# A change to a kernel

A Trainium2 kernel in raw Bass. Each change is traced through the code before it is run; then its result is given, and at the end why.

## The inputs

From the reference program:

~~~python
D_MODEL = 2048
BATCH = 1
SEQ = 512
DEPTH = 1
DEC_BATCH = 8
DEC_SEQ = 1
PAST_LEN = 4096
PAGE_SIZE = 128
D_HG = D_MODEL // 2
D_NSA = D_MODEL - D_HG
HG_DK = 128
HG_DV = 128
HG_HEADS = D_HG // HG_DK
HG_CHUNK = 32
NSA_DH = 64
NSA_HEADS = D_NSA // NSA_DH
NSA_KV_HEADS = 4
NSA_GROUP = NSA_HEADS // NSA_KV_HEADS
KV_DIM = NSA_KV_HEADS * NSA_DH
CMP_L = 32
CMP_D = 16
CMP_R = CMP_L // CMP_D
CMP_HID = 2 * NSA_DH
SLC_L = 64
N_SEL = 16
WINDOW = 512
SLC_QBLK = 16
WIN_QBLK = 128
D_IN = 4 * D_HG + 2 * D_NSA + 6 * KV_DIM + 3 * NSA_HEADS
ALPHA = (2.0 * DEPTH) ** 0.25
BETA = (8.0 * DEPTH) ** -0.25
LN_EPS = 1e-5
RMS_EPS = 1e-6
FORCED_SCORE = 1e4
kernel_name = 'hymba_hgrn2_nsa_decode_step'
_drawn_inputs = setup_inputs
def setup_inputs(seed: int = 0) -> dict:
    key = jax.random.key(seed)
    ks = jax.random.split(key, 16)
    nrm = jax.random.normal
    f32 = jnp.float32
    n_pages = PAST_LEN // PAGE_SIZE
    n_pool = (DEC_BATCH * n_pages * 5) // 4
    win_buf = min(WINDOW, PAST_LEN)
    x_prompt = nrm(ks[0], (BATCH, SEQ, D_MODEL), f32)
    x_sample = nrm(ks[1], (DEC_BATCH, DEC_SEQ, D_MODEL), f32)
    cache_kv = nrm(ks[2], (DEPTH, n_pool, PAGE_SIZE, 4, NSA_KV_HEADS, NSA_DH), f32)
    cache_win = nrm(ks[3], (DEPTH, DEC_BATCH, win_buf, 2, NSA_KV_HEADS, NSA_DH), f32)
    state_hgrn = 0.5 * nrm(ks[4], (DEPTH, DEC_BATCH, HG_HEADS, HG_DK, HG_DV), f32)
    page_table = jax.random.permutation(ks[5], n_pool)[:DEC_BATCH * n_pages].reshape(DEC_BATCH, n_pages).astype(jnp.int32)
    w_in = nrm(ks[6], (DEPTH, D_MODEL, D_IN), f32) * D_MODEL ** -0.5
    hg_lb = nrm(ks[7], (DEPTH + 1, D_HG), f32)
    hg_norm_g = 1.0 + 0.02 * nrm(ks[8], (DEPTH, D_HG), f32)
    cmp_w1 = nrm(ks[9], (DEPTH, 2, CMP_L, NSA_DH, CMP_HID), f32) * (CMP_L * NSA_DH) ** -0.5
    cmp_w2 = nrm(ks[10], (DEPTH, 2, CMP_HID, NSA_DH), f32) * CMP_HID ** -0.5
    cmp_pe = 0.5 * nrm(ks[11], (DEPTH, 2, CMP_L, NSA_DH), f32)
    w_out = nrm(ks[12], (DEPTH, D_MODEL, D_MODEL), f32) * (BETA * D_MODEL ** -0.5)
    ln_g = 1.0 + 0.02 * nrm(ks[13], (DEPTH, D_MODEL), f32)
    ln_b = 0.02 * nrm(ks[14], (DEPTH, D_MODEL), f32)
    return {'x_prompt': x_prompt, 'x_sample': x_sample, 'cache_kv': cache_kv, 'cache_win': cache_win,
            'state_hgrn': state_hgrn, 'page_table': page_table, 'w_in': w_in, 'hg_lb': hg_lb,
            'hg_norm_g': hg_norm_g, 'cmp_w1': cmp_w1, 'cmp_w2': cmp_w2, 'cmp_pe': cmp_pe,
            'w_out': w_out, 'ln_g': ln_g, 'ln_b': ln_b}
def setup_inputs(seed=0):
    import zlib
    import numpy as np
    out = dict(_drawn_inputs(seed))
    spreads = {}
    factors = {'cache_kv': 7.487, 'hg_norm_g': 8.0, 'ln_g': 2.755, 'ln_b': 2.788}
    for name, (base, spread) in spreads.items():
        noise = np.random.default_rng([zlib.crc32(name.encode()), seed]).standard_normal(out[name].shape)
        drawn = base * np.exp(spread * noise) if base else spread * noise
        out[name] = jnp.asarray(drawn.astype(out[name].dtype))
    for name, factor in factors.items():
        out[name] = (out[name] * factor).astype(out[name].dtype)
    return out
~~~

## The kernel

This version passes the check below. Parts that the changes do not touch are left out, as marked.

~~~python
from contextlib import ExitStack
import numpy as np
import concourse.bass as bass
from concourse import mybir
F32 = mybir.dt.float32
I32 = mybir.dt.int32
U32 = mybir.dt.uint32
ALU = mybir.AluOpType
ACT = mybir.ActivationFunctionType
AX_X = mybir.AxisListType.X
P = 128
D = 2048
KT = D // P
SEQ = 512
NB = 8
# ... lines 16 to 19 left out
KVH, G, DH = 4, 4, 64
CL, CD = 32, 16
SL = 64
NSEL = 16
PAST, PAGE, NPAGE = 4096, 128, 32
# ... lines 25 to 48 left out
C_FOLD = C_BD + 8
C_SEL = C_FOLD + 16
C_EPS = C_SEL + 40
# ... lines 52 to 56 left out
def _constants():
# ... lines 58 to 63 left out
    for h in range(KVH):
# ... lines 65 to 67 left out
        c[G * h + np.arange(G), C_SEL + a + np.arange(G)] = 1.0
# ... lines 69 to 103 left out
class Leads:
    def __init__(self, *sems):
        self.sems = sems
    def give(self, eng):
        for s in self.sems:
            eng.sem_inc(s, 1)
    def after(self, eng, s, n):
        eng.wait_ge(s, n + any(s is x for x in self.sems))
def hgrn_phase(nc, io, keep):
    const, masks, oT = keep["const"], keep["masks"], keep["oT"]
    cst = lambda a, n: const[:, a:a + n]
    ident, ones = cst(C_ID, P), cst(C_ONE, P)
    with ExitStack() as ctx:
        sb = lambda name, shape, dt=F32: ctx.enter_context(nc.sbuf_tensor(name, shape, dt))
        ps = lambda name, shape: ctx.enter_context(nc.psum_tensor(name, shape, F32))
# ... lines 119 to 128 left out
        logf, A = sb("logf", [P, SEQ]), sb("A", [P, SEQ])
# ... lines 130 to 161 left out
        after = leads.after
# ... lines 163 to 167 left out
        def _(sp):
# ... lines 169 to 176 left out
            sp.dma_start(const[:], io["const"]).then_inc(par_in, 16)
# ... lines 178 to 219 left out
        def _(pe):
            def project(h, j, first, end):
# ... lines 222 to 228 left out
                for k in range(first, end):
# ... lines 230 to 236 left out
                if end == KT:
# ... lines 238 to 333 left out
        def _(act):
            def empty(h, j, free=None):
                after(act, proj, 4 * h + j + 1)
                if free:
                    after(act, *free)
                nc.scalar.activation(raw[j][:].rearrange("p (a t) -> p a t", a=2), pj[j % 2][:, :, 0:TH],
                                     ACT.Copy).then_inc(evac, 1)
            def keep_strip(j):
                after(act, proj, 4 * HG + j + 1)
                nc.scalar.activation(keep["old"][:, j].rearrange("p (a t) -> p a t", a=2), pj[j % 2][:, :, 0:TH],
                                     ACT.Copy).then_inc(evac, 1)
            def first(h):
# ... lines 346 to 355 left out
                nc.scalar.activation(EA[:], A[:], ACT.Exp)
# ... lines 357 to 360 left out
            def values(h):
                after(act, v_t, h + 1)
                nc.scalar.activation(Vn[:], pM[:], ACT.Copy).then_inc(v_e, 1)
# ... lines 364 to 370 left out
            def decayed(h):
                after(act, kd_t, h + 1)
                nc.scalar.activation(kdn[:], pM[:], ACT.Copy).then_inc(kd_e, 1)
            def norm(h):
                after(act, ms, h + 1)
                nc.scalar.activation(rs[:, 0:SEQ].rearrange("p (a b) -> p a b", a=4), lev[:, 0:4, :], ACT.Ln,
                                     scale=1.0 / P, bias=const[:, C_EPS:C_EPS + 1]).then_inc(lnm, 1)
                nc.scalar.activation(rs[:, SEQ:T], lev[:, 4, 0:NB], ACT.Ln,
                                     scale=1.0 / P, bias=const[:, C_EPS:C_EPS + 1]).then_inc(lnm, 1)
# ... lines 380 to 383 left out
            for j in range(4):
                empty(0, j)
            with act.Fori(0, HG - 1) as i:
                first(i)
                empty(i + 1, 0)
# ... lines 389 to 391 left out
                empty(i + 1, 1, (s_t, i + 1))
                take_values(i)
                empty(i + 1, 2, (o_p, i + 1))
                norm(i)
                empty(i + 1, 3, (gg_r, i + 1))
# ... lines 397 to 408 left out
        def _(v):
# ... lines 410 to 426 left out
            def gates(h):
# ... lines 428 to 434 left out
                nc.vector.tensor_tensor_scan(A[:], masks[:, L_RST:L_RST + SEQ], logf[:], 0.0,
                                             ALU.mult, ALU.add).then_inc(scan, 1)
                after(v, scan, h + 1)
                A4, kd4 = (t[:].rearrange("p (c t) -> p c t", c=NQT) for t in (A, kd))
                nc.vector.tensor_tensor(kd4, A4[:, :, P - 1:P].to_broadcast([P, NQT, P]), A4,
                                        ALU.subtract).then_inc(dlast, 1)
                for n, L in enumerate(LEVELS):
                    a, x = halves(A[:], L), halves(X[n][:], L)
# ... lines 443 to 511 left out
class Chain:
    def __init__(self, eng, sem, i, n, plain=None):
        self.eng, self.sem, self.start, self.n, self.k, self.plain = eng, sem, i * n, n, 0, plain
    def __call__(self, instruction, before_plain=False):
        instruction.then_inc(self.sem, 1)
        self.k += 1
        self.eng.wait_ge(self.sem, self.start + self.k)
        if before_plain:
            self.plain(self.eng)
    def end(self):
        assert self.k == self.n, self.k
def need(eng, sem, n):
    if n > 0:
        eng.wait_ge(sem, n)
def middle_phase(nc, io, keep):
    const, oT, gS, qS, ngS = (keep[n] for n in ("const", "oT", "gS", "qS", "ngS"))
    xT, w = keep["xT"], keep["w"]
    w1, w2v, hb = keep["w1"], keep["w2v"], keep["hb"]
    ident = const[:, C_ID:C_ID + P]
# ... lines 531 to 552 left out
    with ExitStack() as ctx:
        sb = lambda name, shape, dt=F32: ctx.enter_context(nc.sbuf_tensor(name, shape, dt))
        ps = lambda name, shape: ctx.enter_context(nc.psum_tensor(name, shape, F32))
# ... lines 556 to 623 left out
        def _(sp):
# ... lines 625 to 627 left out
            def load(s):
                need(sp, proj, s - 1)
# ... lines 630 to 647 left out
        def _(pe):
            def project(s, a, b):
                if a == 0:
                    need(pe, w_in[s % 2], 16 * (s // 2 - 2))
                    need(pe, evac, before(s) + 1)
# ... lines 653 to 664 left out
            def turn(s):
                pe.wait_ge(evac, s + 1)
                need(pe, copied, s - 1)
                src, out = home(s), (pT, pO)[s % 2]
                for c in range(NQT):
                    mm = nc.tensor.transpose(out[:, c * P:(c + 1) * P], src[:, c * P:(c + 1) * P], ident)
                if s < NKV:
                    need(pe, new_c, s // 4)
                    mm = nc.tensor.transpose(pS[1][0:NB, 0, (s % 4) * P:(s % 4 + 1) * P], src[:, SEQ:T], ident)
                mm.then_inc(turned, 1)
# ... lines 675 to 696 left out
            def scores(U):
# ... lines 698 to 704 left out
                need(pe, p_e, U - 1)
# ... lines 706 to 717 left out
            def turn_weights(U, par):
# ... lines 719 to 726 left out
                if par == 0:
                    need(pe, pe_v, U)
# ... lines 729 to 736 left out
            def values(U):
# ... lines 738 to 741 left out
                if br is None:
                    need(pe, fin, i)
# ... lines 744 to 759 left out
            for k in range(3):
                turn(k)
            for s in range(4, HEAD):
                if s > 4:
                    project(s, 0, KT // 2)
                turn(s - 1)
# ... lines 766 to 788 left out
        def _(act):
            def empty(s):
                act.wait_ge(proj, s + 1)
                for i in range(2, STEPS):
                    if s == q_strip(i):
                        act.wait_ge(s_p, NU * (i - 1))
                    if s == ng_strip(i):
                        act.wait_ge(fin, i - 1)
                nc.scalar.activation(home(s).rearrange("p (a t) -> p a t", a=2), bank(s)[:, :, 0:TH],
                                     ACT.Copy).then_inc(evac, 1)
            def gates():
# ... lines 800 to 802 left out
                for n in range(3):
                    nc.scalar.activation(gS[0:16, n, :], bgT[32 * n:32 * n + 16, SEQ:T], ACT.Sigmoid)
# ... lines 805 to 810 left out
            def exps(U):
# ... lines 812 to 816 left out
                need(act, pt, 2 * (U - 2))
                out, src = spans(Pb[U % 3], brs, qt), spans(pS[U % 2], brs, qt)
                for par in range(2):
                    for r in range(len(brs)):
                        k = par * len(brs) + r
                        ins = nc.scalar.activation(out[:, par, r], src[:, par, r], ACT.Exp,
                                                   bias=nm[U % 2][:, k:k + 1], scale=SCALE,
                                                   accum_out=den[U % 2][:, k:k + 1])
                ins.then_inc(p_e, 1)
            def empty_weights(U):
                i, hp, g, brs, qt = unit(U)
                act.wait_ge(pt, 2 * U + 1)
                need(act, pv, 3 * (i - 1) + (0 if brs is None else brs[-1] + 1) + 1)
                if brs is None:
                    nc.scalar.activation(PTc[:, 0, :], pT[:, 0:P], ACT.Copy).then_inc(pe_a, 1)
                else:
                    nc.scalar.activation(blocks(brs, 0, qt), pT[:, 0:len(brs) * (qt + 1) * P].rearrange(
                        "p (r c n) -> p r c n", r=len(brs), n=P), ACT.Copy).then_inc(pe_a, 1)
            def bend(i):
                act.wait_ge(evac, ng_strip(i) + 1)
                need(act, ng_r, i)
                nc.scalar.activation(th[:], ng[i % 2][:], ACT.Tanh, scale=0.5).then_inc(th_r, 1)
            act.sem_inc(evac, 4)
            for s in range(4, HEAD):
# ... lines 841 to 843 left out
                empty(s)
            gates()
            for t in range(SLOTS):
# ... lines 847 to 851 left out
                if b == KT:
                    empty(s)
# ... lines 854 to 857 left out
        def _(pool):
# ... lines 859 to 873 left out
            def scale(U):
                i, hp, g, brs, qt = unit(U)
                pool.wait_ge(rd_r, U + 1)
                for par in range(2):
                    if brs is None:
                        ins = nc.gpsimd.tensor_tensor(cs[:, par], cs[:, par],
                                                      crd[:, par, :].unsqueeze(2).to_broadcast([P, NQT, 32]), ALU.mult)
                    else:
                        for r in range(len(brs)):
                            p, k = spans(Pb[U % 3], brs, qt)[:, par, r], par * len(brs) + r
                            ins = nc.gpsimd.tensor_scalar(p, p, rd[U % 4][:, k:k + 1], None, ALU.mult)
                    ins.then_inc(sc_r, 1)
# ... lines 886 to 901 left out
        def _(v):
# ... lines 903 to 930 left out
            def top(U):
# ... lines 932 to 934 left out
                if brs is None:
                    need(v, pt, 2 * (U - NU + 1))
# ... lines 937 to 947 left out
                R = len(brs)
                row = spans(pS[b], brs, qt)
                diag = row[:, :, :, qt * P:(qt + 1) * P]
                V.tensor_tensor(diag, diag, const[:, C_CAUS:C_CAUS + P].unsqueeze(1).unsqueeze(1).to_broadcast(
                    [P, 2, R, P]), ALU.add).then_inc(m_d, 1)
                v.wait_ge(m_d, U + 1)
                V.tensor_reduce(mx[b][:, 0:2 * R].rearrange("p (a r) -> p a r", a=2), row, AX_X, ALU.max).then_inc(m_x, 1)
                v.wait_ge(m_x, U + 1)
                V.tensor_scalar(nm[b][:, 0:2 * R], mx[b][:, 0:2 * R], -SCALE, None, ALU.mult).then_inc(nm_r, 1)
            def weigh(U):
# ... lines 958 to 960 left out
                if brs is None:
                    for par in range(2):
                        ins = V.tensor_tensor(cs[:, par], cs[:, par], cm, ALU.mult)
                    ins.then_inc(c_w, 1)
# ... lines 965 to 974 left out
                R = len(brs)
                r = rd[U % 4][:, 0:2 * R]
                V.reciprocal(r, den[U % 2][:, 0:2 * R]).then_inc(rd_a, 1)
# ... lines 978 to 981 left out
                if U >= OWN:
                    v.wait_ge(rd_r, U + 1)
                    for par in range(2):
                        for n in range(R):
                            p, k = spans(Pb[U % 3], brs, qt)[:, par, n], par * R + n
                            ins = V.tensor_scalar(p, p, r[:, k:k + 1], None, ALU.mult)
                        ins.then_inc(sc_v, 1)
            def empty_weights(U):
                i, hp, g, brs, qt = unit(U)
                v.wait_ge(pt, 2 * U + 2)
                need(v, pv, 3 * (i - 1) + (0 if brs is None else brs[-1] + 1) + 1)
# ... lines 993 to 1011 left out
            for s in range(NKV):
                copy_rows(s)
                if s == 2:
                    v.wait_ge(pag_t, 1)
                    V.tensor_scalar(pagf, pS[1][:, 1, 400:400 + NB], 2.0 * PAGE, const[:, C_SUB:C_SUB + 1],
                                    ALU.mult, ALU.add).then_inc(pag_f, 1)
                    v.wait_ge(pag_f, 1)
                    for a in range(2):
                        ins = V.scalar_tensor_tensor(
                            row[:].rearrange("p (b a) r -> p a b r", a=2)[:, a],
                            const[:, C_SLOT + a * CD:C_SLOT + (a + 1) * CD].unsqueeze(1).to_broadcast([P, NB, CD]),
                            2.0, pagf.unsqueeze(2).to_broadcast([P, NB, CD]), ALU.mult, ALU.add)
                    ins.then_inc(row_r, 1)
# ... lines 1025 to 1048 left out
def decode_output_phase(nc, io, keep):
    const, oT, gS, qS, ngS = (keep[n] for n in ("const", "oT", "gS", "qS", "ngS"))
    w1, w2v, hb = (keep[n] for n in ("w1", "w2v", "hb"))
    R, RS = KVH * G, 32 + 2 * G
    NSLC = (NSEL - 1) * SL + 1
    NT = NSEL // 2
# ... lines 1055 to 1058 left out
    ident = const[:, C_ID:C_ID + P]
    cache = io["cache"]
    with ExitStack() as ctx:
        sb = lambda name, shape, dt=F32: ctx.enter_context(nc.sbuf_tensor(name, shape, dt))
        ps = lambda name, shape: ctx.enter_context(nc.psum_tensor(name, shape, F32))
# ... lines 1064 to 1066 left out
        Or, D1, D2 = (big[:, a:a + 4] for a in (0, 4, 8))
# ... lines 1068 to 1078 left out
        pg, pn = sb("pg", [RS, NT * P]), sb("pn", [RS, 260])
        pw = pg[:, 0:WIN]
        PTc, PTg, PTw = sb("PTcd", [P, 2, R]), sb("PTg", [P, NT, R]), sb("PTw", [P, WIN // P, R])
        col = sb("col", [RS, 16])
        gP = sb("gP", [RS, 2, NB])
        acc, om = [sb(f"acc{n}", [R, KVH * DH]) for n in range(2)], sb("om", [P, KVH * DH])
        pc = om[0:RS]
        i4, i16 = sb("i4", [RS, NBLK]), sb("i16", [RS, NBLK])
# ... lines 1087 to 1094 left out
        tb = [ps(f"dtb{n}", [P, 512]) for n in range(2)]
        pH = [ps(f"dpH{n}", [P, 512]) for n in range(3)]
# ... lines 1097 to 1111 left out
        gp, gp_r, ps_r, pw_r = sem("gp"), sem("gp_r"), sem("ps_r"), sem("pw_r")
        x_in = [[sem(f"x_in0_{n}") for n in range(4)], keep["x_in1"]]
        ws_r, diff_r, prod = sem("ws_r"), sem("diff_r"), sem("prod")
# ... lines 1115 to 1117 left out
        tr, ev = [sem("tr0"), sem("tr1")], [sem("ev0"), sem("ev1")]
        k2, k2_e = sem("k2"), sem("k2_e")
        init, bchain, cchain = (sem(n) for n in ("init", "bchain", "cchain"))
        q_r, cs, nm_c, e_c, pn_r, ptc_e, pv_c, acc_r = (
            sem(n) for n in ("q_r", "cs", "nm_c", "e_c", "pn_r", "ptc_e", "pv_c", "acc_r"))
        imp_r, imp, sc_r, rhs_r, ix, gi_r = (sem(n) for n in ("imp_r", "imp", "sc_r", "rhs_r", "ix", "gi_r"))
        ss, nm_s, e_s, sw, nm_w, e_w = (sem(n) for n in ("ss", "nm_s", "e_s", "sw", "nm_w", "e_w"))
        pts_e, ptw_e, pv_s, pv_w, om_r, c_done = (sem(n) for n in ("pts_e", "ptw_e", "pv_s", "pv_w", "om_r", "c_done"))
        wo_in = [[sem(f"wo_in{n}_{a}") for a in range(4)] for n in range(2)]
        z_in, gb_in, y_out = sem("z_in"), sem("gb_in"), sem("y_out")
        mm_r, yp_r, yq_r, ys_r, add_r, adds_r = (sem(n) for n in ("mm", "yp", "yq", "ys", "add", "adds"))
        st_r, mv_r, ln_r, rs_r, cg_r, z_r = (sem(n) for n in ("st", "mv", "lnv", "rs", "cg", "z"))
        block = ctx.enter_context(nc.Block())
        AT = {
            ("second", 0): 27, ("second", 1): 29, "queries": 25, "scores": 31, "weights": 34, "turned": 36,
            "sums": 37, "first": 38, "values": 39, "slots": 40, "bases": 41, "rows": 45,
            ("second", 2): 51, ("second", 3): 53, "fetch0": 54, "keys0": 55, "mix": 56, "acc": 57,
            "fetch1": 63, "keys1": 64, "fetch2": 70, "keys2": 71, "fetch3": 80, "keys3": 81,
            "SCORES": 94, "SCALE": 96, "TURNED": 98, "VALUES": 100, "NEWEST0": 106, "NEWEST1": 108,
            "WSCORES": 109, "WSCALE": 113, "WTURNED": 115, "WVALUES": 116, "SUM": 117, "DONE": 122,
        }
        LAST = {
            "SCORES": 83, "SCALE": 85, "TURNED": 87, "VALUES": 89, "NEWEST0": 90, "NEWEST1": 91,
            "WSCORES": 93, "WSCALE": 95, "WTURNED": 97, "WVALUES": 98, "SUM": 99, "DONE": 103,
        }
        pieces = {}
        for b in range(NB):
            for key, t in (AT | (LAST if b == NB - 1 else {})).items():
                t += 3 * CD * b
                t = t if t < 3 * NSTEP else 3 * NSTEP + 2 * (t - 3 * NSTEP)
# ... lines 1148 to 1157 stand in the diff
        TURNS = {"turned", *QUARTERS, "NEWEST0", "NEWEST1", "TURNED", "WTURNED", "DONE"}
        def unit(t):
            s, n = divmod(t, 3)
            if s % 2 == 1 and n == 2:
                Q, u = (s + 3) // 2, 0
            elif s % 2 == 0:
                Q, u = s // 2 + 1, n + 1
            else:
# ... lines 1166 to 1177 stand in the diff
                put(pieces[t], n)
                used[n] = 2 * t + 3
        def program(eng, do):
            for s in range(NSTEP):
                for n in range(3):
                    do["product"](s, n)
                    then = unit(3 * s + n)
                    if then:
                        do["turn"](*then)
                    name, which = pieces.get(3 * s + n, (None, None))
                    if name in do:
                        do[name](which)
            for u in range(KT * TILES):
                i, k = divmod(u, KT)
                do["output"](i, k)
                name, which = pieces.get(3 * NSTEP + u, (None, None))
                if name in do:
                    do[name](which)
                if k == KT - 1:
                    do["end"](i)
        @block.sync
        def _(sp):
            sp.dma_start(pages, io["pages"].to_broadcast([KVH, NB * NPAGE])).then_inc(pages_in, 16)
            def window(b):
                need(sp, pv_w, b)
                need(sp, w_out, 16 * b)
                win = lambda a, n: io["win"][b, 1 + 4 * a:1 + 4 * (a + n)].rearrange("(p t) e -> p t e", p=n)
# ... lines 1205 to 1213 left out
            def weights(i):
                n, c = loads[i]
                for a in range(4):
                    if i < 2:
                        bank, k = place[NSTEP // 2 - 4 + a, 1 + 2 * n]
                        sp.wait_ge(tr[bank], k + 1)
# ... lines 1220 to 1224 left out
            sp.wait_ge(prod, NSTEP)
# ... lines 1226 to 1251 left out
        def _(pool):
# ... lines 1253 to 1258 left out
            def rows(b, q, par):
                if b:
                    bank, k = place[NJ * b - 4 + q, 3 - 2 * par]
                    pool.wait_ge(tr[bank], k + 1)
# ... lines 1263 to 1291 left out
        def _(pe):
            def free(key):
                bank, k = place[key]
                need(pe, ev[bank], emptied[key][0])
                return bank
            def turn(Q, u):
                m, q = divmod(Q, 4)
                b, kind = divmod(m, 2)
                par, a = UNITS[u]
                if kind == 0 and a == 0:
                    pe.wait_ge(x_in[par][q], 64 * (b + 1))
                bank = free((Q, u))
                for i in range(4):
                    r, hp = 4 * q + 2 * (i // 2) + a, i % 2
                    mm = nc.tensor.transpose(tb[bank][:, i * P:(i + 1) * P],
                                             X[par][:, r, (2 * kind + hp) * P:(2 * kind + hp + 1) * P], ident)
                mm.then_inc(tr[bank], 1)
            def product(s, n):
# ... lines 1310 to 1316 left out
                if n == 0:
                    turned_in((s // 2, 1))
                    if j == 0:
                        need(pe, kept, m)
                else:
                    pe.wait_ge(diff_r, 2 * s + n)
                    if j == 0:
                        need(pe, added, 2 * m - 2 + n)
                left = (ws[:, kind, j], w1[:, kind, j], w1[:, kind, NJ + j])[n]
                right = (Or, D1, D2)[n][:, s % 4]
                mm = nc.tensor.matmul(pH[n][:], left, right, start=(j == 0), stop=(j == NJ - 1))
                if n == 2:
                    mm.then_inc(prod, 1)
                elif j == NJ - 1:
                    mm.then_inc(full[n], 1)
            def output(i, k):
# ... lines 1333 to 1342 left out
                mm = nc.tensor.matmul(pH[i % 2][:], oT[:, k, t * P:(t + 1) * P], wo[c % 2][:, k, :],
# ... lines 1344 to 1346 left out
            def output_rows(i):
# ... lines 1348 to 1350 left out
                need(pe, yq_r, i - 1)
# ... lines 1352 to 1356 left out
            def second(which):
# ... lines 1358 to 1360 left out
                need(pe, k2_e, 2 * m + par)
                if par == 0:
                    need(pe, (acc_r, sc_r)[kind], b + kind)
                if kind == 0:
                    for hd in range(2):
                        mm = nc.tensor.matmul(pK[hd * DH:(hd + 1) * DH, 0:2 * HSUB], w2v[:, 0, :],
                                              hs[par].rearrange("p (a b) n -> p a b n", b=2)[:, :, hd, :],
# ... lines 1368 to 1378 left out
            def scores(b):
                pe.wait_ge(k2_e, 4 * b + 2)
                pe.wait_ge(q_r, b + 1)
                need(pe, gi_r, b)
                scores_of(b, pK[:, 256:512], kcT, NCMP).then_inc(cs, 1)
            def turned(b):
                pe.wait_ge(pn_r, b + 1)
                bank = free(("turned", b))
                for nt in range(2):
                    n = HSUB - nt
                    mm = nc.tensor.transpose(tb[bank][0:n, nt * 64:nt * 64 + RS], pn[:, 1 + nt:2 * HSUB:2],
                                             ident[0:RS, 0:RS])
                mm.then_inc(tr[bank], 1)
            def sums(b):
                pe.wait_ge(imp_r, b + 1)
                nc.tensor.matmul(pK[0:KVH, 0:NBLK], const[0:RS, C_GRP:C_GRP + KVH], i16[:],
                                 start=True, stop=True).then_inc(imp, 1)
            def mix(b):
                pe.wait_ge(ptc_e, b + 1)
                pe.wait_ge(k2_e, 4 * b + 4)
                for nt in range(2):
                    n = HSUB - nt
                    mm = nc.tensor.matmul(pK[0:R, 0:256], PTc[0:n, nt, :], vc[0:n, nt, :],
                                          start=(nt == 0), stop=(nt == 1))
                mm.then_inc(pv_c, 1)
            def rows(b):
                pe.wait_ge(rhs_r, b + 1)
                for a in range(2):
                    mm = nc.tensor.matmul(pK[:, 256:256 + KVH * NT], const[0:KVH, C_HALF + a * P:C_HALF + (a + 1) * P],
                                          rhs[:, a].rearrange("p h t -> p (h t)"), start=(a == 0), stop=(a == 1))
                mm.then_inc(ix, 1)
            def keys(q):
                def do(b):
                    pe.wait_ge(k_c, 4 * b + q + 1)
                    bank = free((QUARTERS[q], b))
                    for hp in range(2):
                        for t in range(2):
                            n = SL if 2 * q + t == NT - 1 else P
                            j = 2 * hp + t
                            mm = nc.tensor.transpose(tb[bank][:, j * P:j * P + n],
                                                     Kc[0:n, t, 2 * hp:2 * hp + 2, :].rearrange("p h d -> p (h d)"),
                                                     ident[0:n, 0:n])
                    mm.then_inc(tr[bank], 1)
                return do
            def turned_in(key):
                bank, k = place[key]
                pe.wait_ge(ev[bank], emptied[key][1])
            def chosen_scores(b):
                turned_in((QUARTERS[3], b))
                pe.wait_ge(kn_r, b + 1)
                need(pe, e_w, b)
                need(pe, om_r, b)
                scores_of(b, pS, KgT, 512)
                scores_of(b, pS, KgT, NSLC - 512, 512).then_inc(ss, 1)
            def newest(b, hp):
# ... lines 1434 to 1436 left out
                for j in range(4):
                    mm = nc.tensor.transpose(tb[bank][:, j * P:(j + 1) * P], Wt[:, j, hp * P:(hp + 1) * P], ident)
                mm.then_inc(tr[bank], 1)
# ... lines 1440 to 1444 left out
            def chosen_turned(b):
                pe.wait_ge(ps_r, b + 1)
                bank = free(("TURNED", b))
                for t in range(NT):
                    n = min(P, NSLC - t * P)
                    mm = nc.tensor.transpose(tb[bank][0:n, t * 64:t * 64 + RS], pg[:, t * P:t * P + n],
                                             ident[0:RS, 0:RS])
                mm.then_inc(tr[bank], 1)
            def chosen_values(b):
                pe.wait_ge(pts_e, b + 1)
                pe.wait_ge(v_r, 4 * b + 4)
                pe.wait_ge(new_in, 16 * b + 16)
                need(pe, om_r, b)
                for t in range(NT):
                    n = min(P, NSLC - t * P)
                    q = t % 4
                    mm = nc.tensor.matmul(pO[32 * q:32 * q + R, 0:256], PTg[0:n, t, :],
                                          Vg[0:n, t].rearrange("p h d -> p (h d)"), start=(t < 4), stop=False)
                mm.then_inc(pv_s, 1)
            def newest_turned(b):
                pe.wait_ge(pw_r, b + 1)
                bank = free(("WTURNED", b))
                for t in range(WIN // P):
                    mm = nc.tensor.transpose(tb[bank][:, t * 64:t * 64 + RS], pw[:, t * P:(t + 1) * P],
                                             ident[0:RS, 0:RS])
                mm.then_inc(tr[bank], 1)
            def newest_values(b):
                pe.wait_ge(ptw_e, b + 1)
                for t in range(WIN // P):
                    mm = nc.tensor.matmul(pO[32 * t:32 * t + R, 0:256], PTw[:, t, :], Wt[:, t, 256:512],
                                          start=False, stop=True)
                mm.then_inc(pv_w, 1)
            def done(b):
                pe.wait_ge(om_r, b + 1)
                bank = free(("DONE", b))
                for hp in range(2):
# ... lines 1481 to 1491 stand in the diff
                "turned": turned, "sums": sums, "mix": mix, "rows": rows,
                **{QUARTERS[q]: keys(q) for q in range(4)}, "SCORES": chosen_scores, "NEWEST0": lambda b: newest(b, 0),
                "NEWEST1": lambda b: newest(b, 1), "WSCORES": newest_scores, "TURNED": chosen_turned,
                "VALUES": chosen_values, "WTURNED": newest_turned, "WVALUES": newest_values, "DONE": done})
            pe.wait_ge(c_done, 4 * NB)
            for i in range(TILES, 4 * NQT):
                if i == 3 * NQT:
                    output_rows(0)
                if i == 3 * NQT + 2:
                    output_rows(1)
                if i == 3 * NQT + 3:
                    output_rows(2)
# ... lines 1504 to 1509 stand in the diff
            if free_of:
                eng.wait_ge(*free_of)
            src = tb[bank][:, 0:m] if m == WIN else tb[bank][:].rearrange("p (a n) -> p a n", a=2)[:, :, 0:m]
            nc.vector.tensor_copy(dst, src).then_inc(ev[bank], 1)
        def key_pieces(eng):
            def chosen(q):
                a, m = q * 2 * P, 2 * P if q < 3 else P + SL
                return lambda b: empty_keys(eng, (QUARTERS[q], b), KgT[:, :, a:a + m], m,
                                            ((ss, sw)[q // 2], b) if b else None)
            def newest(hp):
                return lambda b: empty_keys(eng, (f"NEWEST{hp}", b), KwT[:, hp, :], WIN, (ss, b + 1))
            return {**{QUARTERS[q]: chosen(q) for q in range(4)}, **{f"NEWEST{hp}": newest(hp) for hp in range(2)}}
        @block.scalar
# ... lines 1523 to 1539 stand in the diff
                A(hs[1].rearrange("p a n -> p (a n)"), pH[0][:], ACT.Copy).then_inc(kept, 1)
            def bend(m, par):
                act.wait_ge(added, 2 * m + par + 1)
                need(act, hs_r, 2 * m + par)
                if keyed[0]:
                    bank, k = place[keyed[0]]
                    act.wait_ge(tr[bank], k + 1)
                A(sg, hs[par].rearrange("p a n -> p (a n)"), ACT.Sigmoid,
                  bias=hb[:, m % 2:m % 2 + 1]).then_inc(bent, 1)
                bends[0] = 2 * m + par + 1
            def product(s, n):
                m, j = divmod(s, NJ)
                if (j, n) == (NJ - 1, 0):
                    keep_sum(m)
                if (j, n) == (NJ - 1, 2):
                    bend(m, 0)
                if (j, n) == (0, 0) and m:
                    bend(m - 1, 1)
            def output(i, k):
                if (i, k) == (0, 0):
                    bend(2 * NB - 1, 1)
            def scores(b):
                act.wait_ge(nm_c, b + 1)
                A(pc[:, 0:NCMP], pK[0:RS, 256:256 + NCMP], ACT.Exp, bias=col[:, 1:2], scale=SCALE,
                  accum_out=col[:, 2:3]).then_inc(e_c, 1)
            def chosen_scores(b):
                act.wait_ge(nm_s, b + 1)
                A(pg[:, 0:NSLC], pS[0:RS, 0:NSLC], ACT.Exp, bias=col[:, 4:5], scale=SCALE,
                  accum_out=col[:, 5:6]).then_inc(e_s, 1)
            def newest_scores(b):
                act.wait_ge(nm_w, b + 1)
                A(pw[:], pS[0:RS, 0:WIN], ACT.Exp, bias=col[:, 8:9], scale=SCALE,
                  accum_out=col[:, 9:10]).then_inc(e_w, 1)
            def fetch(q):
                def do(b):
                    act.wait_ge(g_in, 512 * b + 128 * (q + 1))
                    if 4 * b + q:
                        bank, k = place[QUARTERS[q - 1], b if q else b - 1]
                        act.wait_ge(tr[bank], k + 1)
                    need(act, hs_r, bends[0])
                    keyed[0] = QUARTERS[q], b
                    A(Kc[:], KV[:, :, :, 0:DH], ACT.Copy).then_inc(k_c, 1)
                return do
            def gather(i):
                act.wait_ge(yp_r, i + 1)
                need(act, ys_r, i)
                for q in range(NQ4):
                    ins = A(yq[:, q, :], pS[32 * q:32 * q + NB, i % 2 * 512:(i % 2 + 1) * 512], ACT.Copy)
                ins.then_inc(yq_r, 1)
            def root(n, t, m):
                act.wait_ge(mv_r, n + 1)
                A(mv[0:m, t, 2:3], mv[0:m, t, 1:2], ACT.Ln, bias=const[0:m, C_EPS + 1:C_EPS + 2]).then_inc(ln_r, 1)
# ... lines 1592 to 1601 stand in the diff
            root(0, 0, P)
            root(1, 1, P)
            gather(1)
            root(2, 2, P)
            gather(2)
            gather(3)
            root(3, NQT, NB)
            root(4, 3, P)
        @block.vector
        def _(v):
            V = nc.vector
            chains = {}
            def differences(Q):
                bank = place[Q, 3][0]
                v.wait_ge(ev[bank], emptied[Q, 3][1])
                need(v, prod, 2 * Q - 2)
                for s in (2 * Q % 4, 2 * Q % 4 + 1):
                    V.tensor_tensor(D1[:, s], D2[:, s], Or[:, s], ALU.subtract).then_inc(diff_r, 1)
                    e, o = (t[:, s].rearrange("p (h n) -> p h n", h=KVH) for t in (D2, Or))
                    v.wait_ge(diff_r, 4 * Q + 2 * (s % 2) + 1)
# ... lines 1622 to 1627 stand in the diff
                v.wait_ge(kept, m + 1)
                if par == 0:
                    v.wait_ge(full[1], m + 1)
                else:
                    v.wait_ge(prod, NJ * (m + 1))
                need(v, k2, 2 * (m - 1) + par + 1)
                V.tensor_tensor(hs[par].rearrange("p a n -> p (a n)"), pH[1 + par][:],
                                hs[1].rearrange("p a n -> p (a n)"), ALU.add).then_inc(added, 1)
            def finish(m, par):
                v.wait_ge(bent, 2 * m + par + 1)
                h = hs[par].rearrange("p a n -> p (a n)")
                V.scalar_tensor_tensor(h, h, hb[:, m % 2:m % 2 + 1], sg, ALU.add, ALU.mult).then_inc(hs_r, 1)
            def product(s, n):
                m, j = divmod(s, NJ)
                if j == NJ - 1 and n:
                    join_sum(m, n - 1)
                if j == 0 and n < 2 and m:
                    finish(m - 1, n)
            def output(i, k):
                if i == 0 and k < 2:
                    finish(2 * NB - 1, k)
            def second(which):
                m, par = which
                v.wait_ge(k2, 2 * m + par + 1)
                if m % 2 == 0:
                    V.tensor_copy(kcT[:].rearrange("p a (n t) -> p a n t", t=2)[:, :, :, par:par + 1],
                                  pK[:, 0:2 * HSUB].rearrange("p (a n) -> p a n", a=2).unsqueeze(3)).then_inc(k2_e, 1)
# ... lines 1655 to 1658 left out
            def picked(bank, n, t, m):
                return tb[bank][0:n, t * 64:(t + m) * 64].rearrange("p (t h r) -> p t h r", h=2, r=32)[:, :, :, 0:2 * G]
            def queries(b):
                for hp in range(2):
                    for par in range(2):
                        rows = slice(par * DH, (par + 1) * DH)
                        a = par * G
                        ins = V.tensor_copy(qbd[b % 2][rows, hp, a:a + G].unsqueeze(2),
                                            qS[rows, hp * G:(hp + 1) * G, b:b + 1])
                ins.then_inc(q_r, 1)
            def scores(b):
                c = chains["b", b] = Chain(v, bchain, b, 12)
                v.wait_ge(cs, b + 1)
                c(V.tensor_reduce(col[:, 0:1], pK[0:RS, 256:256 + NCMP], AX_X, ALU.max))
# ... lines 1673 to 1683 left out
            def turned(b):
                bank, k = place["turned", b]
                v.wait_ge(tr[bank], k + 1)
# ... lines 1687 to 1689 left out
                v.sem_inc(ev[bank], 1)
# ... lines 1691 to 1705 left out
            def weigh(b):
                v.wait_ge(pv_c, b + 1)
                V.tensor_scalar(acc[b % 2][:], pK[0:R, 0:256], gS[:, 0, b:b + 1], None, ALU.mult).then_inc(acc_r, 1)
            def slots(b):
                c = chains["b", b]
                c(V.tensor_tensor(oh, const[0:KVH, C_SLOT:C_SLOT + NBLK].unsqueeze(1).to_broadcast([KVH, NSEL, NBLK]),
                                  idxf[:].unsqueeze(2).to_broadcast([KVH, NSEL, NBLK]), ALU.is_equal))
                c(V.tensor_tensor(oh, oh, rb[:, b:b + 1, :].to_broadcast([KVH, NSEL, NBLK]), ALU.mult))
            def bases(b):
                c = chains["b", b]
                c(V.tensor_reduce(base[:], oh, AX_X, ALU.add))
                c.end()
                for a in range(2):
                    half = base[:].rearrange("p (t a) -> p a t", a=2)[:, a:a + 1, :]
                    ins = V.tensor_tensor(rhs[:, a], half.to_broadcast([KVH, KVH, NT]),
                                          const[0:KVH, C_EXP:C_EXP + 32].rearrange("p (h t) -> p h t", t=NT),
                                          ALU.mult)
                ins.then_inc(rhs_r, 1)
            def rows(b):
# ... lines 1725 to 1727 left out
                V.tensor_tensor(gi[b % 2][:], pK[:, 256:256 + KVH * NT], const[:, C_ROW:C_ROW + KVH * NT],
                                ALU.add).then_inc(gi_r, 1)
            def fetch(q):
                def do(b):
                    v.wait_ge(g_in, 512 * b + 128 * (q + 1))
                    need(v, pv_s, b)
                    if q < 3:
                        V.tensor_copy(Vg[:, 2 * q:2 * q + 2], KV[:, :, :, RUN - DH:RUN]).then_inc(v_r, 1)
                    else:
                        V.tensor_copy(Vg[:, NT - 2], KV[:, 0, :, RUN - DH:RUN])
                        V.tensor_copy(Vg[0:SL, NT - 1], KV[0:SL, 1, :, RUN - DH:RUN]).then_inc(v_r, 1)
                        need(v, sw, b)
                        V.tensor_copy(KgT[:, :, NSLC - 1:NSLC], keep["ksS"][:, :, b:b + 1]).then_inc(kn_r, 1)
                return do
            def chosen_scores(b):
                c = chains["c", b] = Chain(v, cchain, b, 7)
                v.wait_ge(ss, b + 1)
                c(V.tensor_reduce(col[:, 3:4], pS[0:RS, 0:NSLC], AX_X, ALU.max))
                V.tensor_scalar(col[:, 4:5], col[:, 3:4], -SCALE, None, ALU.mult).then_inc(nm_s, 1)
            def newest_scores(b):
                c = chains["c", b]
                v.wait_ge(sw, b + 1)
                c(V.tensor_reduce(col[:, 7:8], pS[0:RS, 0:WIN], AX_X, ALU.max))
                V.tensor_scalar(col[:, 8:9], col[:, 7:8], -SCALE, None, ALU.mult).then_inc(nm_w, 1)
            def chosen_turned(b):
                bank, k = place["TURNED", b]
                v.wait_ge(tr[bank], k + 1)
# ... lines 1755 to 1757 left out
                v.sem_inc(ev[bank], 1)
            def newest_turned(b):
                bank, k = place["WTURNED", b]
                v.wait_ge(tr[bank], k + 1)
                V.tensor_copy(packed(PTw[:]), picked(bank, P, 0, WIN // P)).then_inc(ptw_e, 1)
                v.wait_ge(ptw_e, b + 1)
                v.sem_inc(ev[bank], 1)
# ... lines 1765 to 1776 left out
            def add_up(b):
# ... lines 1778 to 1781 left out
                V.tensor_tensor(om[0:R], om[0:R], acc[b % 2][:], ALU.add).then_inc(om_r, 1)
            def done(b):
                chains["c", b].end()
                bank, k = place["DONE", b]
                v.wait_ge(tr[bank], k + 1)
                for hp in range(2):
                    for par in range(2):
                        d, a = slice(par * DH, (par + 1) * DH), hp * R + (2 * hp + par) * G
                        V.tensor_tensor(oT[d, HG + hp * G:HG + (hp + 1) * G, SEQ + b:SEQ + b + 1],
                                        tb[bank][d, a:a + G].unsqueeze(2), ngS[d, hp * G:(hp + 1) * G, b:b + 1],
                                        ALU.mult).then_inc(c_done, 1)
                v.wait_ge(c_done, 4 * b + 4)
                v.sem_inc(ev[bank], 1)
# ... lines 1795 to 1799 left out
            def add(i):
                c, t = divmod(i, NQT)
                v.wait_ge(mm_r, i + 1)
                if i == 0:
                    v.wait_ge(z_in, 16 * NQT)
                join(t, c, P, pH[i % 2][:], add_r, i + 1)
            def add_rows(i):
                c = (2, 0, 3, 1)[i]
                if i == 0:
                    v.wait_ge(z_in, 16 * (NQT + 1))
                v.wait_ge(yq_r, i + 1)
                V.tensor_reduce(ys, yq.rearrange("p q n -> p n q"), AX_X, ALU.add).then_inc(ys_r, 1)
                v.wait_ge(ys_r, i + 1)
                join(NQT, c, NB, ys, adds_r, i + 1)
            def norm(n, t, m):
                v.wait_ge(st_r, (14, 15, 17, 19, 20)[n])
                V.bn_aggr(mv[0:m, t, 0:2], stats[0:m, t].rearrange("p c s -> p (c s)")).then_inc(mv_r, 1)
                v.wait_ge(mv_r, n + 1)
                V.scalar_tensor_tensor(z[t][0:m], z[t][0:m], mv[0:m, t, 0:1], gb[0:m, 0], ALU.subtract,
                                       ALU.mult).then_inc(cg_r, 1)
                v.wait_ge(cg_r, n + 1)
                v.wait_ge(rs_r, n + 1)
                step = D if n < NQT else 512
                for a in range(0, D, step):
                    part = z[t][0:m, a:a + step]
                    V.scalar_tensor_tensor(part, part, mv[0:m, t, 3:4], gb[0:m, 1, a:a + step], ALU.mult,
                                           ALU.add).then_inc(z_r, 1)
            V.tensor_tensor(ws, w1[:, :, 0:NJ], w1[:, :, NJ:2 * NJ], ALU.add).then_inc(ws_r, 1)
            V.memset(pS[:], 0.0).then_inc(init, 1)
# ... lines 1829 to 1835 stand in the diff
            for a in range(2):
                ins = V.tensor_scalar(r3[:, :, a:a + 1], pages.unsqueeze(2), float(PAGE), float(SL * a),
                                      ALU.mult, ALU.add)
            ins.then_inc(rb_r, 1)
            v.wait_ge(rb_r, 1)
            v.wait_ge(init, 6)
            program(v, {
                "product": product, "turn": turn, "output": output, "end": add,
                "second": second, "queries": queries, "scores": scores, "weights": weights, "turned": turned,
                "sums": sums, "first": first, "values": values, "acc": weigh, "slots": slots, "bases": bases,
                "rows": rows, "SCORES": chosen_scores, "WSCORES": newest_scores, "TURNED": chosen_turned,
                "WTURNED": newest_turned, "SCALE": chosen_scaled,
                "WSCALE": newest_scaled, "SUM": add_up, "DONE": done, **{FETCH[q]: fetch(q) for q in range(4)}, **key_pieces(V)})
            v.wait_ge(gb_in, 16)
            for i in range(TILES, 3 * NQT):
                add(i)
            add_rows(0)
            for t in range(2):
                add(3 * NQT + t)
                norm(t, t, P)
            add_rows(1)
            add(3 * NQT + 2)
            norm(2, 2, P)
            add_rows(2)
            add_rows(3)
            norm(3, NQT, NB)
            add(3 * NQT + 3)
            norm(4, 3, P)
def build(nc, io):
    with ExitStack() as ctx:
        def tile(stack, name, shape, dt=F32):
            keep[name] = stack.enter_context(nc.sbuf_tensor(name, shape, dt))
# ... lines 1868 to 1870 left out
        tile(ctx, "const", [P, C_N])
        tile(ctx, "oT", [P, KT, T])
        tile(ctx, "gS", [16, 3, NB])
# ... lines 1874 to 1884 left out
        keep["x_in1"] = [nc.alloc_semaphore(f"x_in1_kept{n}") for n in range(4)]
        ctx.callback(lambda: nc.clear_and_free_semaphores(keep["x_in1"]))
        with ExitStack() as early:
# ... lines 1888 to 1891 left out
            keep["pj0"] = early.enter_context(nc.psum_tensor("pj0", [P, 2, 512], F32))
# ... lines 1893 to 1895 left out
def _columns():
# ... lines 1897 to 1902 left out
    own = [((2 * hp + d // DH) * G + g) * DH + d % DH for hp in range(2) for g in range(G)]
    strips += [nq0 + o for o in own]
    strips += [kv0 + s * P + d for s in range(NKV)]
    strips += [ng0 + o for o in own]
    strips.append(np.where(d % 32 < KVH * G, np.minimum(bg0 + d // 32 * KVH * G + d % 32, bg0 + NW - 1), -1))
    return strips, own
def kernel(x_prompt, x_sample, cache_kv, cache_win, state_hgrn, page_table, w_in, hg_lb, hg_norm_g,
# ... lines 1910 to 1914 left out
    strips, own = _columns()
# ... lines 1916 to 1918 left out
    rows = np.concatenate([np.arange(HG * P)] + [HG * P + o for o in own])
    wo = f(w_out)[0][rows].reshape(KT, P, 4, 512).transpose(2, 1, 0, 3)
    arrays = {
        "const": _constants(),
# ... lines 1923 to 1957 left out
~~~

## The check

Each version is built for the chip and then run in the instruction-level simulator with its race detector on. The run must end, and the outputs must be finite and agree with the reference within bounds. A version can fail by a data race, a semaphore race, a deadlock, NaN or inf, wrong values, a read of memory that it has not written, or a refusal by the build. The simulator fills memory that was never written with NaN and refuses most reads of bytes that still belong to an earlier tile.

## Change 1, to the kernel above

~~~diff
--- before.py
+++ after.py
@@ -1148,10 +1148,10 @@
                 assert t not in pieces and t < 3 * NSTEP + KT * TILES
                 pieces[t] = ("second", (2 * b + key[1] // 2, key[1] % 2)) if isinstance(key, tuple) else (key, b)
         place, had, counts, emptied = {}, [0, 0], [0, 0], {}
-        def put(key, bank):
-            place[key], emptied[key] = (bank, had[bank]), (counts[bank], counts[bank] + 1)
+        def put(key, bank, n=1):
+            place[key], emptied[key] = (bank, had[bank]), (counts[bank], counts[bank] + n)
             had[bank] += 1
-            counts[bank] += 1
+            counts[bank] += n
         FETCH = "fetch0", "fetch1", "fetch2", "fetch3"
         QUARTERS = "keys0", "keys1", "keys2", "keys3"
         UNITS = (1, 0), (1, 1), (0, 0), (0, 1)
@@ -1166,12 +1166,12 @@
                 return None
             return (Q, u) if Q < NSTEP // 2 else None
         for u in range(5):
-            put(((0, u) if u < 4 else (1, 0)), u % 2)
+            put(((0, u) if u < 4 else (1, 0)), u % 2, 2)
         used = [0, 1]
         for t in range(3 * NSTEP + KT * TILES):
             then = unit(t) if t < 3 * NSTEP else None
             if then:
-                put(then, then[1] % 2)
+                put(then, then[1] % 2, 2)
                 used[then[1] % 2] = 2 * t + 2
             if t in pieces and pieces[t][0] in TURNS:
                 n = used.index(min(used))
@@ -1481,11 +1481,11 @@
                     mm = nc.tensor.matmul(tb[bank][:, hp * R:(hp + 1) * R], om[:, hp * P:(hp + 1) * P],
                                           const[:, C_FOLD:C_FOLD + R], start=True, stop=True)
                 mm.then_inc(tr[bank], 1)
+            nc.tensor.matmul(pH[2][0:RS, 0:3 * NB], const[0:R, C_SEL:C_SEL + RS], gS[:].rearrange("p n b -> p (n b)"),
+                             start=True, stop=True).then_inc(gp, 1)
             for u in range(4):
                 turn(0, u)
             turn(1, 0)
-            nc.tensor.matmul(pH[2][0:RS, 0:3 * NB], const[0:R, C_SEL:C_SEL + RS], gS[:].rearrange("p n b -> p (n b)"),
-                             start=True, stop=True).then_inc(gp, 1)
             program(pe, {
                 "product": product, "turn": turn, "output": output,
                 "end": lambda i: None, "second": second, "scores": scores,
@@ -1504,6 +1504,18 @@
                     output_rows(3)
                 for k in range(KT):
                     output(i, k)
+        def empty(eng, Q, u, hd):
+            bank, k = place[Q, u]
+            par, a = UNITS[u]
+            eng.wait_ge(tr[bank], k + 1)
+            need(eng, prod, 2 * Q - 2)
+            dst = (D2, Or)[par][a * DH:(a + 1) * DH, 2 * (Q % 2):2 * (Q % 2) + 2].rearrange(
+                "p j (h b n) -> p j h b n", h=2, b=2)[:, :, :, hd]
+            own = tb[bank][hd * DH:(hd + 1) * DH].rearrange("p (j h n) -> p j h n", j=2, h=2)
+            if hd:
+                nc.vector.tensor_copy(dst, own).then_inc(ev[bank], 1)
+            else:
+                nc.scalar.activation(dst, own, ACT.Copy).then_inc(ev[bank], 1)
         def empty_keys(eng, key, dst, m, free_of=None):
             bank, k = place[key]
             eng.wait_ge(tr[bank], k + 1)
@@ -1523,17 +1535,6 @@
         def _(act):
             A = nc.scalar.activation
             keyed, bends = [None], [0]
-            def turn(Q, u):
-                bank, k = place[Q, u]
-                par, a = UNITS[u]
-                act.wait_ge(tr[bank], k + 1)
-                need(act, prod, 2 * Q - 2)
-                dst = (D2, Or)[par][a * DH:(a + 1) * DH, 2 * (Q % 2):2 * (Q % 2) + 2].rearrange(
-                    "p j (h b n) -> p j h b n", h=2, b=2)
-                for hd in range(2):
-                    ins = A(dst[:, :, :, hd], tb[bank][hd * DH:(hd + 1) * DH].rearrange(
-                        "p (j h n) -> p j h n", j=2, h=2), ACT.Copy)
-                ins.then_inc(ev[bank], 1)
             def keep_sum(m):
                 act.wait_ge(full[0], m + 1)
                 need(act, k2, 2 * m)
@@ -1592,10 +1593,10 @@
                 act.wait_ge(ln_r, n + 1)
                 A(mv[0:m, t, 3:4], mv[0:m, t, 2:3], ACT.Exp, scale=-0.5).then_inc(rs_r, 1)
             for u in range(4):
-                turn(0, u)
-            turn(1, 0)
+                empty(act, 0, u, 0)
+            empty(act, 1, 0, 0)
             program(act, {
-                "product": product, "turn": turn, "output": output, "end": lambda i: None,
+                "product": product, "turn": lambda Q, u: empty(act, Q, u, 0), "output": output, "end": lambda i: None,
                 "scores": scores, "SCORES": chosen_scores, "WSCORES": newest_scores,
                 **{FETCH[q]: fetch(q) for q in range(4)}})
             gather(0)
@@ -1622,6 +1623,7 @@
                     V.tensor_tensor(e[:, :, 0:HSUB - 1], e[:, :, 1:HSUB], o[:, :, 0:HSUB - 1],
                                     ALU.subtract).then_inc(diff_r, 1)
             def turn(Q, u):
+                empty(v, Q, u, 1)
                 if u == 3:
                     differences(Q)
             def join_sum(m, par):
@@ -1829,7 +1831,10 @@
             V.memset(pK[0:RS, 256:512], 0.0).then_inc(init, 1)
             v.wait_ge(gp, 1)
             V.tensor_copy(gP[:].rearrange("p n b -> p (n b)"), pH[2][0:RS, NB:3 * NB]).then_inc(gp_r, 1)
+            for u in range(4):
+                empty(v, 0, u, 1)
             differences(0)
+            empty(v, 1, 0, 1)
             v.wait_ge(gp_r, 1)
             v.wait_ge(pages_in, 16)
             r3 = rb[:].rearrange("p b (g a) -> p (b g) a", a=2)
~~~

### Trace

1. Hunks in order.
 - `put` gains `n=1`; `emptied[key]` and `counts[bank]` advance by n.
 - Turn keys are put with n=2, piece keys with 1.
 - The `gp` matmul into `pH[2]` moves before the five first turns on PE.
 - A new `empty(eng, Q, u, hd)` reads half of `tb[bank]`, writes `Or` or `D2`, and increments `ev[bank]`.
 - ACT's `turn` is removed; its first calls and its `program` entry become `empty(act, ..., 0)`.
 - DVE's `turn` calls `empty(v, Q, u, 1)` before `differences`.
 - DVE's preamble adds four empties before `differences(0)` and one after.

2. Counts. In the preamble, bank 0 gets (0,0), (0,2), (1,0) with `emptied` (0,2), (2,4), (4,6); bank 1 gets (0,1), (0,3) with (0,2), (2,4). Each `empty` increments once on ACT and once on DVE, which is 2. Pieces go through `put(pieces[t], n)`, where n is the bank and the count is the default 1. `empty_keys` gives one increment, and `turned`, `TURNED`, `WTURNED`, `DONE` give one `v.sem_inc(ev[bank], 1)` each. Sums agree.

3. Can a wait on `ev` be met by the wrong increments, now that two engines raise it in either order? An increment for tenant k needs `tr[bank] >= k+1`, and PE raises that only after `need(pe, ev[bank], emptied[key][0])`, the total of all earlier tenants. For (0,2) that is 2: ACT's and DVE's halves of (0,0), and nothing else can have added. `turned_in` and `differences` wait for `emptied[key][1]`, again a full total; a later tenant cannot contribute before that total has been reached. No printed wait asks for the odd value between the two halves. Closed by `free`.

4. Do ACT and DVE collide in the PSUM bank? `own = tb[bank][hd * DH:(hd + 1) * DH]` gives ACT partitions 0-63 and DVE 64-127. These are quadrants 0,1 against 2,3. The Trainium skill's PSUM page says the collision is per bank and 32-partition quadrant, and that different quadrants of one bank ran clean. PE's next transpose there covers all 128 partitions but waits for both halves through `free`.

5. Do the SBUF writes overlap? The 512 columns of a slot split as h=2, b=2, n=128; `hd` indexes b. For u=0, UNITS (1,0): `Or[0:64]`, ACT writes columns 0-127 and 256-383 of each slot, DVE 128-255 and 384-511. These bytes are disjoint. DVE reads partitions 64-127 and writes 0-63 when a=0; both starts are quadrant starts, and dim 0 alone carries the partitions. Shapes are [64,2,2,128] on both sides, fp32, with one PSUM input: legal on VectorE.

6. Does `differences(Q)` see all of `Or` and `D2`? It waits only for bank 1's (Q,3): 4 at Q=0. That includes ACT's (0,3) half, and ScalarE is strict FIFO, so ACT's (0,0) to (0,2) are finished. It includes DVE's own (0,3) half. DVE's own (0,2) write on bank 0 is not awaited by itself. The Vector page warns that the drain is no visibility fence for a consecutive read after write; here the wait on the completion of a later DVE instruction stands between. VectorE is a strict FIFO and a held semaphore on the last of several ops covers the earlier ones, as an op behind in the pipe finishes after those ahead. Nothing stays open.

7. PE's readers. `product(s, 0)` waits `turned_in((s // 2, 1))`: at s=0, `ev[1] >= 2`, meaning ACT and DVE both finished (0,1) and so (0,0), which are the two halves of `Or`. `D1` and `D2` go by `diff_r`, raised after step 6's wait. At s=127, Q=63, the same form holds.

8. Reuse of slots. `need(eng, prod, 2 * Q - 2)` for Q=2 asks 2, so products of steps 0 and 1 are done; slots 0 and 1 are free. DVE's difference writes to those slots precede these products through `diff_r >= 2*s + n`. Both engines carry the wait; the removed ACT `turn` had the same two waits, so none is lost.

9. Deadlock in the preamble. DVE waits `gp` before its first empty, while PE's `turn(0, 2)` now needs DVE's half of (0,0). With the old place of `gp` that would be a cycle; the matmul now comes first. It reads `const` and `gS`, filled in earlier phases. Then turns 0 to 3 are emptied by both; DVE's `differences(0)` waits `ev[1] >= 4`, which ACT supplies without DVE's help; `turn(1, 0)` needs `ev[0] >= 4`, supplied before `differences(0)`.

10. `pH[2]` with the move: DVE copies it to `gP` before its empties, and `product(0, 2)` waits `diff_r >= 2`, later in DVE order. The overwrite is ordered behind the read.

11. Deadlock in the program. Order per position is product, turn, piece on all engines. At t=0, PE does product(0,0), then turn (1,1) with `ev[1] >= 4`; DVE's empty follows. At t=5 (s=1, n=2), DVE's empty of (2,0) needs `prod >= 2`, given by PE's product(1,2) at the same position before its turn. Here `divmod(Q, 4)` makes a sum 8 steps, so a sum ends at t=23: DVE's `join_sum(m, 1)` needs `prod`, raised by PE's product there, and comes before the DVE turn. ACT's `bend(m, 0)` needs `added` from t=22. At t=24, `bend(m, 1)` needs `hs_r` from `finish(m, 0)`, issued in DVE's product before its turn.

12. The tight point is t=71: ACT's `bend` waits for `tr` of keys2, which PE issues after turn (Q,0) at the same position, while ACT has not emptied that turn. Would keys2 need that bank? The turn sets `used[0] = 144`; bank 1 last had (12,3) at t=68, so `used[1]` is 138, and keys2 goes to bank 1, emptied by both at t=68. No cycle. The pattern repeats every 48 positions.

13. PE pieces that wait on DVE look back: `rows` at 45 on `bases` at 41, `SCORES` at 94 on `fetch3` at 80, `DONE` at 122 on `SUM` at 117. So DVE's new stalls for `tr` wait on PE work that needs only earlier DVE positions. The waits in left-out lines (`weights`, `values`, PE's `newest`) cannot be checked here.

14. Last positions: `unit` returns None for Q=64 and the tail turns vanish on all engines alike, since `then` comes from the same function.

15. Weighing: no fault was met. The riskiest new access is DVE's read of `tb[bank][64:128]` beside ACT's of 0-63, closed by the quadrant split in `own` and by `put(then, then[1] % 2, 2)`. What remains is a checker that works by whole bank or dislikes two unordered increments. Forecast: the version should pass.

Verdict before the run: it passes the check (chance of passing: 83 in 100).

### Result

The version passed the check. It also gave the right result on a Trainium2 chip.

## Why change 1 passed

A near version deadlocked:

~~~text
DeadlockException: Deadlock detected!
simulate(): machine quiescent with 37 timeline(s) still parked — deadlock:
  core 0 I-10333: parked on SemWait { wait: SyncWait { sync_type: semaphore, id: 130, ant_name: Some("d_tr0"), wait_mode: sem_ge_imm, wait_value: Some(2), wait_reg: None }, receive_overhead_ns: 8 }
  core 0 I-11482: parked on SemWait { wait: SyncWait { sync_type: semaphore, id: 106, ant_name: Some("d_gp"), wait_mode: sem_ge_imm, wait_value: Some(1), wait_reg: None }, receive_overhead_ns: 7 }
[cut]
~~~

From that version to this one:

~~~diff
--- before.py
+++ after.py
@@ -1482,9 +1482,9 @@
                                           const[:, C_FOLD:C_FOLD + R], start=True, stop=True)
                 mm.then_inc(tr[bank], 1)
+            nc.tensor.matmul(pH[2][0:RS, 0:3 * NB], const[0:R, C_SEL:C_SEL + RS], gS[:].rearrange("p n b -> p (n b)"),
+                             start=True, stop=True).then_inc(gp, 1)
             for u in range(4):
                 turn(0, u)
             turn(1, 0)
-            nc.tensor.matmul(pH[2][0:RS, 0:3 * NB], const[0:R, C_SEL:C_SEL + RS], gS[:].rearrange("p n b -> p (n b)"),
-                             start=True, stop=True).then_inc(gp, 1)
             program(pe, {
                 "product": product, "turn": turn, "output": output,
~~~

The easiest place to break was the start, where DVE became a second emptier of `tb[bank]`. With `put(..., u % 2, 2)`, PE's `turn(0, 2)` needs `ev[0]` at 2: ACT's half of (0,0) and DVE's half. But DVE runs `v.wait_ge(gp, 1)` before its first `empty(v, 0, u, 1)`. The `gp` matmul must therefore stand ahead of `turn(0, 2)` in PE's queue, and here it does. It reads `const` and `gS` and needs nothing from the two emptiers.

In the near version the matmul followed `turn(1, 0)`. PE stops at `turn(0, 2)` for DVE's increment, DVE waits for `gp`, and `gp` stands behind PE's stop. The message fits: one timeline parked on `d_gp` at 1, likely DVE's; one on `d_tr0` at 2, likely ACT in `empty(act, 0, 2, 0)`, where k = 1. PE's own line is not among those printed.

In the kernel before the change the late matmul was safe, because ACT alone emptied these turns and never waited for `gp`.

The deciding rule comes from the code: an engine executes its program in order, so a signal must not stand behind a wait that the signal's receiver can meet only after it has got that signal. Sharing the bank is safe by `own`: ACT reads partitions 0-63 and DVE 64-127, different quadrants in the skill page on PSUM.

The trace in hindsight. The forecast was right. Step 9 decided it: it names the cycle that the near version ran into.

Step 9 is false in "which ACT supplies without DVE's help": `ev[1] >= 4` is two ACT and two DVE increments, for (0,1) and (0,3). DVE's two precede `differences(0)`, so there is still no cycle.

Step 12 is false in "The pattern repeats every 48 positions" for the last batch: 71 + 336 = 407 exceeds 383, so keys2 moves to 430, where no turn or bend runs.

Step 13 left waits in unprinted lines open; the pass settles them for this schedule, and the checker doubts of step 15. Step 6's claim that the last DVE completion covers earlier ones is an inference.

To carry over. When a second engine takes over part of emptying a PSUM bank, list what that engine waits for before its first emptying, and check that the producer issues those signals ahead of its first turn that needs the bank back.
